# Setup stage: normalising the input rows in place before the PE transpose, and moving one weight split between engines

A Trainium2 kernel in raw Bass, reviewed for correctness before it was run.

## The reference

~~~python
import jax, jax.numpy as jnp
from jax import lax
import numpy as np
D_MODEL = 1024
BATCH = 1
SEQ = 1024
DEPTH = 1
MLSTM_HEADS = 4
MLSTM_HEAD_DIM = 256
MLSTM_WIDTH = MLSTM_HEADS * MLSTM_HEAD_DIM
MLSTM_CHUNK = 64
CONV_WIDTH = 4
ATTN_GROUPS = ((128, 1), (512, 4), (2048, 16))
N_GROUPS = len(ATTN_GROUPS)
HEADS_PER_GROUP = 4
ATTN_HEAD_DIM = 128
ATTN_HEADS = N_GROUPS * HEADS_PER_GROUP
ATTN_QKV_WIDTH = ATTN_HEADS * ATTN_HEAD_DIM
ATTN_OUT_WIDTH = HEADS_PER_GROUP * ATTN_HEAD_DIM
ROPE_DIM = ATTN_HEAD_DIM // 4
ROPE_THETA = 500000.0
EPS = 1e-6
IN_SPLITS = (MLSTM_WIDTH, MLSTM_WIDTH, MLSTM_WIDTH, MLSTM_WIDTH, MLSTM_HEADS, MLSTM_HEADS,
             ATTN_QKV_WIDTH, ATTN_QKV_WIDTH, ATTN_QKV_WIDTH, ATTN_OUT_WIDTH, D_MODEL, D_MODEL)
IN_WIDTH = sum(IN_SPLITS)
kernel_name = 'hybrid_mlstm_dilated_attn_block'
def rms_norm(x, gain):
    xf = x.astype(jnp.float32)
    y = xf * lax.rsqrt(jnp.mean(xf * xf, axis=-1, keepdims=True) + EPS)
    return (y * gain.astype(jnp.float32)).astype(x.dtype)
def causal_depthwise_conv(x, w, b):
    y = lax.conv_general_dilated(x, w[:, None, :], window_strides=(1,),
                                 padding=((CONV_WIDTH - 1, 0),),
                                 dimension_numbers=('NWC', 'WIO', 'NWC'),
                                 feature_group_count=x.shape[-1])
    return y + b
def partial_rotary(t, positions):
    half = ROPE_DIM // 2
    inv_freq = ROPE_THETA ** (-jnp.arange(half, dtype=jnp.float32) / half)
    ang = positions.astype(jnp.float32)[..., None] * inv_freq
    cos = jnp.cos(ang)[:, :, None, :]
    sin = jnp.sin(ang)[:, :, None, :]
    tr = t[..., :ROPE_DIM].astype(jnp.float32)
    x1, x2 = tr[..., :half], tr[..., half:]
    rot = jnp.concatenate([x1 * cos - x2 * sin, x2 * cos + x1 * sin], axis=-1)
    return jnp.concatenate([rot.astype(t.dtype), t[..., ROPE_DIM:]], axis=-1)
def mlstm_chunkwise(q, k, v, i_pre, f_pre):
    B, S, H, Dh = q.shape
    L = MLSTM_CHUNK
    NC = S // L
    f32 = jnp.float32
    def to_chunks(t):
        t = t.reshape((B, NC, L, H) + t.shape[3:])
        return jnp.moveaxis(t, (1, 3), (0, 2))
    qc = to_chunks(q.astype(f32))
    kc = to_chunks(k.astype(f32))
    vc = to_chunks(v.astype(f32))
    igc = to_chunks(i_pre.astype(f32))
    ac = jnp.cumsum(to_chunks(jax.nn.log_sigmoid(f_pre.astype(f32))), axis=-1)
    causal = jnp.tril(jnp.ones((L, L), dtype=bool))
    def step(carry, inp):
        C, n, m = carry
        qj, kj, vj, aj, ij = inp
        g = aj[..., -1]
        dmat = aj[..., :, None] - aj[..., None, :] + ij[..., None, :]
        dmat = jnp.where(causal, dmat, -jnp.inf)
        inter = aj + m[..., None]
        m_row = jnp.maximum(inter, jnp.max(dmat, axis=-1))
        w_intra = jnp.exp(dmat - m_row[..., None])
        w_inter = jnp.exp(inter - m_row)
        s = jnp.einsum('bhld,bhsd->bhls', qj, kj) * w_intra
        num = jnp.einsum('bhls,bhse->bhle', s, vj) + w_inter[..., None] * jnp.einsum('bhld,bhde->bhle', qj, C)
        den = jnp.sum(s, axis=-1) + w_inter * jnp.einsum('bhld,bhd->bhl', qj, n)
        h = num / jnp.maximum(jnp.abs(den), jnp.exp(-m_row))[..., None]
        w_state = g[..., None] - aj + ij
        m_new = jnp.maximum(g + m, jnp.max(w_state, axis=-1))
        decay = jnp.exp(g + m - m_new)
        kw = jnp.exp(w_state - m_new[..., None])[..., None] * kj
        C_new = decay[..., None, None] * C + jnp.einsum('bhld,bhle->bhde', kw, vj)
        n_new = decay[..., None] * n + jnp.sum(kw, axis=2)
        return (C_new, n_new, m_new), h
    init = (jnp.zeros((B, H, Dh, Dh), f32), jnp.zeros((B, H, Dh), f32), jnp.zeros((B, H), f32))
    _, hs = lax.scan(step, init, (qc, kc, vc, ac, igc))
    return hs.transpose(1, 0, 3, 2, 4).reshape(B, S, H, Dh)
def dilated_window_attention(q, k, v, window, dilation):
    B, S, H, Dh = q.shape
    span = window // dilation
    blk = span
    U = S // dilation
    nb = -(-U // blk)
    Up = nb * blk
    def strided(t):
        t = t.reshape(B, U, dilation, H, Dh).transpose(0, 3, 2, 1, 4)
        t = jnp.pad(t, ((0, 0), (0, 0), (0, 0), (0, Up - U), (0, 0)))
        return t.reshape(B, H, dilation, nb, blk, Dh)
    def with_prev(t):
        prev = jnp.pad(t, ((0, 0), (0, 0), (0, 0), (1, 0), (0, 0), (0, 0)))[:, :, :, :nb]
        return jnp.concatenate([prev, t], axis=4)
    qb = strided(q)
    kb = with_prev(strided(k))
    vb = with_prev(strided(v))
    scores = jnp.einsum('bhrnqd,bhrnkd->bhrnqk', qb, kb,
                        preferred_element_type=jnp.float32) * (Dh ** -0.5)
    p = jnp.arange(blk)[:, None]
    sk = jnp.arange(2 * blk)[None, :]
    delta = p + blk - sk
    band = (delta >= 0) & (delta <= span)
    key_u = jnp.arange(nb)[:, None, None] * blk - blk + sk[None]
    valid = band[None] & (key_u >= 0)
    scores = jnp.where(valid, scores, -jnp.inf)
    mx = jnp.max(scores, axis=-1, keepdims=True)
    e = jnp.exp(scores - mx)
    den = jnp.sum(e, axis=-1)
    out = jnp.einsum('bhrnqk,bhrnkd->bhrnqd', e, vb.astype(jnp.float32)) / den[..., None]
    lse = mx[..., 0] + jnp.log(den)
    out = out.reshape(B, H, dilation, Up, Dh)[:, :, :, :U].transpose(0, 3, 2, 1, 4).reshape(B, S, H, Dh)
    lse = lse.reshape(B, H, dilation, Up)[:, :, :, :U].transpose(0, 3, 2, 1).reshape(B, S, H)
    return out, lse
def setup_inputs(seed: int = 0) -> dict:
    key = jax.random.key(seed)
    ks = jax.random.split(key, 20)
    f32 = jnp.float32
    def nrm(k, shape, s):
        return jax.random.normal(k, shape, f32) * s
    x = nrm(ks[0], (BATCH, SEQ, D_MODEL), 1.0)
    c = nrm(ks[1], (BATCH, D_MODEL), 1.0)
    positions = (jax.random.randint(ks[2], (BATCH, 1), 0, 1024) + jnp.arange(SEQ)[None, :]).astype(jnp.int32)
    w_ada = nrm(ks[3], (DEPTH, D_MODEL, 3 * D_MODEL), D_MODEL ** -0.5)
    b_ada = nrm(ks[4], (DEPTH, 3 * D_MODEL), 0.02)
    g_norm = 1.0 + nrm(ks[5], (DEPTH, D_MODEL), 0.02)
    w_in = nrm(ks[6], (DEPTH, D_MODEL, IN_WIDTH), D_MODEL ** -0.5)
    b_igate = nrm(ks[7], (DEPTH, MLSTM_HEADS), 0.1)
    b_fgate = 3.0 + 3.0 * jax.random.uniform(ks[8], (DEPTH, MLSTM_HEADS), f32)
    w_conv = nrm(ks[9], (DEPTH, CONV_WIDTH, MLSTM_WIDTH), CONV_WIDTH ** -0.5)
    b_conv = nrm(ks[10], (DEPTH, MLSTM_WIDTH), 0.02)
    w_q_mlstm = nrm(ks[11], (DEPTH, MLSTM_HEADS, MLSTM_HEAD_DIM, MLSTM_HEAD_DIM), MLSTM_HEAD_DIM ** -0.5)
    w_k_mlstm = nrm(ks[12], (DEPTH, MLSTM_HEADS, MLSTM_HEAD_DIM, MLSTM_HEAD_DIM), MLSTM_HEAD_DIM ** -0.5)
    g_mlstm_head = 1.0 + nrm(ks[13], (DEPTH, MLSTM_HEADS, MLSTM_HEAD_DIM), 0.02)
    skip_mlstm = 1.0 + nrm(ks[14], (DEPTH, MLSTM_WIDTH), 0.02)
    w_out_mlstm = nrm(ks[15], (DEPTH, MLSTM_WIDTH, D_MODEL), MLSTM_WIDTH ** -0.5)
    w_out_attn = nrm(ks[16], (DEPTH, ATTN_OUT_WIDTH, D_MODEL), ATTN_OUT_WIDTH ** -0.5)
    w_out = nrm(ks[17], (DEPTH, D_MODEL, D_MODEL), D_MODEL ** -0.5)
    g_final = 1.0 + nrm(ks[18], (D_MODEL,), 0.02)
    return {'x': x, 'c': c, 'positions': positions, 'w_ada': w_ada, 'b_ada': b_ada,
            'g_norm': g_norm, 'w_in': w_in, 'b_igate': b_igate, 'b_fgate': b_fgate,
            'w_conv': w_conv, 'b_conv': b_conv, 'w_q_mlstm': w_q_mlstm, 'w_k_mlstm': w_k_mlstm,
            'g_mlstm_head': g_mlstm_head, 'skip_mlstm': skip_mlstm, 'w_out_mlstm': w_out_mlstm,
            'w_out_attn': w_out_attn, 'w_out': w_out, 'g_final': g_final}
def reference(x, c, positions, w_ada, b_ada, g_norm, w_in, b_igate, b_fgate, w_conv, b_conv,
              w_q_mlstm, w_k_mlstm, g_mlstm_head, skip_mlstm, w_out_mlstm, w_out_attn, w_out, g_final):
    B, S, _ = x.shape
    f32 = jnp.float32
    split_at = np.cumsum(IN_SPLITS)[:-1].tolist()
    for l in range(DEPTH):
        mod = jax.nn.silu(c) @ w_ada[l] + b_ada[l]
        shift, scale, gate = jnp.split(mod[:, None, :], 3, axis=-1)
        h = rms_norm(x, g_norm[l]) * (1.0 + scale) + shift
        proj = h @ w_in[l]
        xa, va, oa, za, ia, fa, qa, ka, vat, zb, ga, gb = jnp.split(proj, split_at, axis=-1)
        xc = jax.nn.silu(causal_depthwise_conv(xa, w_conv[l], b_conv[l]))
        xc_h = xc.reshape(B, S, MLSTM_HEADS, MLSTM_HEAD_DIM)
        q_m = jnp.einsum('bshd,hde->bshe', xc_h, w_q_mlstm[l])
        k_m = jnp.einsum('bshd,hde->bshe', xc_h, w_k_mlstm[l]) * (MLSTM_HEAD_DIM ** -0.5)
        v_m = va.reshape(B, S, MLSTM_HEADS, MLSTM_HEAD_DIM)
        h_m = mlstm_chunkwise(q_m, k_m, v_m, ia + b_igate[l], fa + b_fgate[l])
        h_m = jax.nn.sigmoid(oa.reshape(B, S, MLSTM_HEADS, MLSTM_HEAD_DIM).astype(f32)) * h_m
        h_m = rms_norm(h_m, g_mlstm_head[l]).reshape(B, S, MLSTM_WIDTH).astype(x.dtype)
        h_m = h_m + skip_mlstm[l] * xc
        y_m = (h_m * jax.nn.silu(za)) @ w_out_mlstm[l]
        qh = partial_rotary(qa.reshape(B, S, ATTN_HEADS, ATTN_HEAD_DIM), positions)
        kh = partial_rotary(ka.reshape(B, S, ATTN_HEADS, ATTN_HEAD_DIM), positions)
        vh = vat.reshape(B, S, ATTN_HEADS, ATTN_HEAD_DIM)
        outs = []
        lses = []
        for gi, (window, dilation) in enumerate(ATTN_GROUPS):
            sl = slice(gi * HEADS_PER_GROUP, (gi + 1) * HEADS_PER_GROUP)
            o_g, lse_g = dilated_window_attention(qh[:, :, sl], kh[:, :, sl], vh[:, :, sl], window, dilation)
            outs.append(o_g)
            lses.append(lse_g)
        wts = jax.nn.softmax(jnp.stack(lses, axis=0), axis=0)
        o_a = jnp.sum(wts[..., None] * jnp.stack(outs, axis=0), axis=0)
        o_a = o_a.reshape(B, S, ATTN_OUT_WIDTH).astype(x.dtype)
        y_a = (o_a * jax.nn.silu(zb)) @ w_out_attn[l]
        merged = jax.nn.sigmoid(ga) * y_m + jax.nn.sigmoid(gb) * y_a
        x = x + gate * (merged @ w_out[l])
    return rms_norm(x, g_final)
_drawn_inputs = setup_inputs
def setup_inputs(seed=0):
    import zlib
    import numpy as np
    out = dict(_drawn_inputs(seed))
    spreads = {}
    factors = {'g_norm': 3.55,
     'b_igate': 64.0,
     'b_conv': 5.349,
     'g_mlstm_head': 64.0,
     'skip_mlstm': 24.437,
     'g_final': 8.685}
    for name, (base, spread) in spreads.items():
        noise = np.random.default_rng([zlib.crc32(name.encode()), seed]).standard_normal(out[name].shape)
        drawn = base * np.exp(spread * noise) if base else spread * noise
        out[name] = __import__('jax').numpy.asarray(drawn.astype(out[name].dtype))
    for name, factor in factors.items():
        out[name] = (out[name] * factor).astype(out[name].dtype)
    return out
~~~

## The kernel before

This version passed the check below.

Parts that the change does not touch are left out, as marked.

~~~python
from contextlib import ExitStack
import numpy as np
import concourse.bass as bass
from concourse import mybir
F32, F32R, I32 = mybir.dt.float32, mybir.dt.float32r, mybir.dt.int32
ACT, ALU, AX = mybir.ActivationFunctionType, mybir.AluOpType, mybir.AxisListType
P = 128
D = 1024
S = 1024
KT = D // P
HALF = 512
HEADS, DH = 4, 256
NCH = S // P
GROUPS = 3
DIL = (1, 4, 16)
ROPE, THETA = 32, 500000.0
EPS = 1e-6
NEG = -1e30
SCALE = 128.0 ** -0.5
KSCALE = DH ** -0.5
MAIN = 18
CHUNKS = MAIN + 1
FOLD = 2
MERGE0 = HEADS * CHUNKS
XA, VA, OA, QKV, ZA, ZB = 0, 2, 4, 6, 15, 17
TOKEN_BANKS = {VA: (2, 3, 4, 5), OA: (0, 1, 6, 7)}
AHEAD = 4
NADA = 5
BY_DVE = (0, 1, 6, 7)
BY_ACT = tuple(t for t in range(NCH) if t not in BY_DVE)
PI = float(np.pi)
# ... lines 32 to 56 left out
def build(nc, a, out):
    with ExitStack() as top:
        def sem(name):
            return top.enter_context(nc.semaphore(name))
        def sb(name, shape, dt=F32, ctx=top):
            return ctx.enter_context(nc.sbuf_tensor(name, shape, dt))
        def dram(name, shape):
            return nc.dram_tensor(name, shape, F32, kind="Internal").ap()
        ps = top.enter_context(nc.psum_tensor("banks", [P, 8, HALF], F32))
# ... lines 66 to 111 left out
        small_in, pos_in, g_ready, gate_read, x2_split, acc_out = (sem(n) for n in ("small_in", "pos_in", "g_ready", "gate_read", "x2_split", "acc_out"))
        def first_weights(sp, q):
            if q >= 2:
                sp.wait_ge(w_split, q + 1)
            sp.dma_start(ring["wraw"][:, q % 2, :], a["w_all"][q]).then_inc(w_in[q % 2], 16)
        stages = [setup(nc, a, sem, ps, locals()), mix(nc, a, sem, ps, locals()), merge(nc, a, sem, ps, locals()), finish(nc, a, out, sem, ps, locals())]
        block = top.enter_context(nc.Block())
# ... lines 119 to 126 left out
        @block.tensor
        def _(pe):
            for stage in stages:
                stage["tensor"](pe)
        @block.scalar
        def _(act):
            for stage in stages:
                stage["scalar"](act)
        @block.vector
        def _(dve):
            for stage in stages:
                stage["vector"](dve)
def buffers(sb, ctx, table):
    return {name: sb(name, shape, dt, ctx) for name, shape, dt in table}
RING = [("wraw", [P, 2, D], F32), ("whi", [P, 2, D], F32R), ("wlo", [P, 2, D], F32R)]
SETTING = [
    ("s_wada", [P, NADA, D], F32),
    ("s_gw_raw", [P, KT, 64], F32), ("s_gw_hi", [P, KT, 64], F32R), ("s_gw_lo", [P, KT, 64], F32R),
    ("s_gn", [P, KT], F32), ("s_bc", [P, 2 * KT], F32), ("s_ms", [P, 3, KT], F32), ("s_xs", [P, 6, KT], F32),
    ("s_apart", [P, 432], F32),
    ("s_x2_hi", [P, D], F32R), ("s_x2_lo", [P, D], F32R),
    ("s_xnT", [P, KT, S], F32), ("s_crow", [P, 3, D], F32), ("s_sq", [P, D], F32), ("s_scale", [P, NCH, P], F32),
]
GATING = [("g_apart", [P, 17464], F32), ("g_rows", [HEADS, 6, S], F32), ("g_between", [P, 2136], F32), ("g_starts", [HEADS, S], F32)]
STREAM = [
    ("qa", [P, 2, 2, S], F32),
    ("num1", [P, S], F32),
]
MIXING = [
    ("v1", [P, NCH, DH + 2], F32), ("og", [P, NCH, DH], F32),
    ("hc", [P, HEADS, 4, NCH], F32), ("gr", [P, P], F32), ("dec", [P, HEADS, NCH], F32),
    ("turn", [P, 2, 3 + S], F32),
    ("cv", [P, S], F32), ("sg", [P, S], F32), ("xc", [P, 2, S], F32),
    ("fold", [P, 2, 2, DH], F32R),
    ("sw", [P, 2, P], F32), ("kw", [P, 2, DH], F32), ("cst", [P, 2, DH + 1], F32),
    ("hin", [P, DH + 1], F32), ("hnb", [P, DH + 1], F32), ("small", [P, 4], F32), ("vr", [P, 6, NCH], F32),
    ("sm", [P, 2, 2, 2 * P], F32), ("pT", [P, 2, 2, P], F32), ("nm", [P, 2, 2], F32), ("acc", [P, D], F32), ("part", [P, HALF], F32),
    ("num0", [P, S], F32), ("ew", [P, NCH, P], F32), ("qm", [P, 2, S], F32), ("vt", [P, NCH, P], F32), ("szb", [P, S], F32),
    ("st", [P, GROUPS, NCH, 2], F32), ("ct", [P, GROUPS, NCH, 2], F32), ("cw", [P, 4, GROUPS, NCH], F32),
    ("hpa", [P, HEADS, 2, 8], F32), ("cosT", [ROPE, S], F32), ("sinT", [ROPE, S], F32),
    ("rc", [ROPE, 2], F32), ("gb", [P, 2], F32), ("mprev", [HEADS, NCH], F32), ("wlast", [HEADS, NCH], F32), ("halfpi", [P, 1], F32),
    ("cc", [P, 2, KT], F32),
]
FINISHING = [
    ("m_hi", [P, 2, KT, P], F32R), ("m_lo", [P, 2, KT, P], F32R),
    ("gate", [P, D], F32), ("gf", [P, D], F32),
    ("bg", [P, D], F32), ("ones", [P, P], F32), ("x_rows", [P, 2, D], F32), ("y", [P, 2, D], F32), ("yg", [P, 2, D], F32),
    ("junk", [P, D], F32), ("row_stats", [P, 2, 7], F32),
]
def setup(nc, a, sem, ps, T):
    ident, zero, one, band, diag = T["ident"], T["zero"], T["one"], T["band"], T["diag"]
    h_hi, h_lo, x_raw = T["h_hi"], T["h_lo"], T["raw_lo"]
    m = T["mixing"]
    rc, gb, mprev, halfpi, cc = (m[n] for n in ("rc", "gb", "mprev", "halfpi", "cc"))
    starts = T["gating"]["g_starts"]
    wraw, whi, wlo = (T["ring"][n] for n in ("wraw", "whi", "wlo"))
    tile_in, w_in, w_split, pool_s, proj = (T[n] for n in ("tile_in", "w_in", "w_split", "pool_s", "proj"))
    small_in, pos_in, g_ready, x2_split = (T[n] for n in ("small_in", "pos_in", "g_ready", "x2_split"))
    wada, gw_raw, gw_hi, gw_lo, gn, bc, ms, xs, _, x2_hi, x2_lo, xnT, crow, sq, scale = T["setting"].values()
    c_in, gw_in = sem("c_in"), sem("gw_in")
    ada_in = [sem(f"ada_in{j}") for j in range(NADA)]
    ada_used, gw_split, consts, setup_s = sem("ada_used"), sem("gw_split"), T["consts"], sem("pool_setup")
    c_sig, c_silu, x_warm, x_sq, x_var, x_root, x_scale, x_turned, x_kept = \
        (sem(n) for n in ("c_sig", "c_silu", "x_warm", "x_sq", "x_var", "x_root", "x_scale", "x_turned", "x_kept"))
    ms_ready, h_full, h_high, h_low, x2_high, dve_s = (sem(n) for n in ("ms_ready", "h_full", "h_high", "h_low", "x2_high", "dve_setup"))
    def turn_bank(t):
        return 2 + 2 * (t % 3)
    def sync(sp):
        sp.dma_start(crow[:, 0, :], a["c_row"].broadcast_to([P, D])).then_inc(c_in, 16)
        sp.dma_start(cc[:, 0, :], a["c_cols"]).then_inc(c_in, 16)
        T["first_weights"](sp, 0)
        for t in range(NCH):
            sp.dma_start(x_raw[:, t, :], a["x"][t * P:(t + 1) * P, :]).then_inc(tile_in[t], 16)
        for j in range(2 * KT):
            if j == 2:
                sp.dma_start(gw_raw[:], a["w_gates"].rearrange("p (k c) -> p k c", k=KT)).then_inc(gw_in, 16)
                T["first_weights"](sp, 1)
                sp.dma_start(m["hpa"][:], a["head_params"]).then_inc(T["hp_in"], 16)
            if j >= NADA:
                sp.wait_ge(ada_used, j - NADA + 1)
            sp.dma_start(wada[:, j % NADA, :], a["w_ada_cols"][j]).then_inc(ada_in[j % NADA], 16)
            if j in (6, 8):
                T["first_weights"](sp, j // 2 - 1)
    def gpsimd(pool):
        nc.gpsimd.memset(zero[:], 0.0).then_inc(setup_s, 1)
        nc.gpsimd.memset(ident[:], 0.0).then_inc(setup_s, 1)
        nc.gpsimd.memset(band[:], 0.0).then_inc(setup_s, 1)
        nc.gpsimd.memset(diag[:], 0.0).then_inc(setup_s, 1)
        nc.gpsimd.memset(halfpi[:], PI / 2).then_inc(setup_s, 1)
        nc.gpsimd.memset(starts[:], 1.0).then_inc(setup_s, 1)
        nc.gpsimd.memset(mprev[:], 0.0).then_inc(setup_s, 1)
        pool.wait_ge(setup_s, 7)
        nc.gpsimd.affine_select(out=ident[:], in_=ident[:], compare_op=ALU.not_equal, fill=1.0, base=0,
                                pattern=[[-1, P]], channel_multiplier=1).then_inc(consts, 1)
        nc.gpsimd.affine_select(out=band[:, 0:P], in_=band[:, 0:P], compare_op=ALU.is_ge, fill=NEG, base=0,
                                pattern=[[1, P]], channel_multiplier=-1).then_inc(consts, 1)
        nc.gpsimd.affine_select(out=band[:, P:], in_=band[:, P:], compare_op=ALU.is_ge, fill=NEG, base=0,
                                pattern=[[-1, P]], channel_multiplier=1).then_inc(consts, 1)
        nc.gpsimd.affine_select(out=diag[:], in_=diag[:], compare_op=ALU.is_ge, fill=NEG, base=0,
                                pattern=[[-1, P]], channel_multiplier=1).then_inc(consts, 1)
        nc.gpsimd.memset(starts[:, 0::P], 0.0).then_inc(consts, 1)
        nc.gpsimd.memset(one[:], 1.0).then_inc(consts, 1)
        pool.wait_ge(consts, 6)
        nc.gpsimd.memset(diag[64:128, 0:64], NEG).then_inc(consts, 1)
        pool.wait_ge(consts, 7)
        pool.sem_inc(w_split, 2)
        def weights(q):
            pool.wait_ge(w_in[q], 16)
            nc.gpsimd.tensor_tensor(whi[:, q, :], wraw[:, q, :], zero[:].broadcast_to([P, D]), ALU.add).then_inc(pool_s, 1)
            pool.wait_ge(pool_s, q + 1)
            nc.gpsimd.tensor_tensor(wlo[:, q, :], wraw[:, q, :], whi[:, q, :].bitcast(F32), ALU.subtract).then_inc(w_split, 1)
        weights(0)
        pool.wait_ge(x_scale, NCH)
        weights(1)
        pool.wait_ge(gw_in, 16)
        nc.gpsimd.tensor_tensor(gw_hi[:], gw_raw[:], zero[:].unsqueeze(2).broadcast_to([P, KT, 64]), ALU.add).then_inc(gw_split, 1)
        pool.wait_ge(gw_split, 1)
        nc.gpsimd.tensor_tensor(gw_lo[:], gw_raw[:], gw_hi[:].bitcast(F32), ALU.subtract).then_inc(gw_split, 1)
    def scalar(act):
        for b in range(2):
            act.sem_inc(T["kept"][b], 1)
        A = nc.scalar.activation
        act.dma_start(gn[:], a["g_cols"]).then_inc(small_in, 16)
        act.dma_start(bc[:], a["b_cols"]).then_inc(small_in, 16)
        act.dma_start(gb[:], a["gate_bias"]).then_inc(small_in, 16)
        act.dma_start(rc[:], a["rope_const"]).then_inc(small_in, 16)
        act.wait_ge(c_in, 32)
        A(crow[:, 1, :], crow[:, 0, :], ACT.Sigmoid).then_inc(c_sig, 1)
        A(cc[:, 1, :], cc[:, 0, :], ACT.Sigmoid).then_inc(c_sig, 1)
        def root(b):
            act.wait_ge(x_var, b + 1)
            A(xs[:, 2, 4 * b:4 * b + 4], xs[:, 1, 4 * b:4 * b + 4], ACT.Abs_reciprocal_sqrt).then_inc(x_root, 1)
        def square(t):
            act.wait_ge(tile_in[t], 16)
            if t > BY_ACT[0]:
                act.wait_ge(x_sq, t - BY_ACT[0])
            A(sq[:], x_raw[:, t, :], ACT.Square, accum_out=xs[:, 0, t:t + 1]).then_inc(x_sq, 1)
        def keep_turned(t):
            act.wait_ge(x_turned, t + 1)
            for h in range(2):
                A(xnT[:, 4 * h:4 * h + 4, t * P:(t + 1) * P], ps[:, turn_bank(t) + h, :].rearrange("p (k c) -> p k c", k=4),
                  ACT.Copy).then_inc(x_kept, 1)
        def high(k, part):
            act.wait_ge(ms_ready, k + 1)
            A(h_hi[:, k, part], xnT[:, k, part], ACT.Identity, scale=ms[:, 0, k:k + 1], bias=ms[:, 1, k:k + 1]).then_inc(h_high, 1)
        act.wait_ge(consts, 7)
        A(xs[:, 2, 7:8], one[:], ACT.Abs_reciprocal_sqrt).then_inc(x_warm, 1)
        act.wait_ge(x_warm, 1)
        act.dma_start(m["szb"][0:ROPE, :].bitcast(I32), a["positions"].partition_broadcast(ROPE)).then_inc(pos_in, 16)
        for t in BY_ACT:
            square(t)
            if t == NCH // 2 - 1:
                root(0)
        for t in range(NCH):
            if t == NCH // 2 - 1:
                root(1)
            if t == NCH - 2:
                act.wait_ge(x_kept, NCH)
                high(0, slice(0, HALF))
            keep_turned(t)
        act.wait_ge(x_kept, 2 * NCH)
        for k in range(KT):
            high(k, slice(0, S) if k else slice(HALF, S))
            act.wait_ge(h_high, k + 2)
            A(xnT[:, k, :], xnT[:, k, :], ACT.Identity, scale=ms[:, 0, k:k + 1], bias=ms[:, 1, k:k + 1]).then_inc(h_full, 1)
        act.wait_ge(w_in[0], 32)
        A(x2_hi[:], wraw[:, 0, :], ACT.Copy).then_inc(x2_high, 1)
    def vector(dve):
        step = Steps(dve, dve_s)
        v = nc.vector
        for s, n in ((T["ua_done"], 1), (T["out_used"], 4), (T["masked"], 1)):
            dve.sem_inc(s, n)
        dve.wait_ge(c_sig, 2)
        v.tensor_tensor(crow[:, 1, :], crow[:, 0, :], crow[:, 1, :], ALU.mult).then_inc(c_silu, 1)
        v.tensor_tensor(cc[:, 1, :], cc[:, 0, :], cc[:, 1, :], ALU.mult).then_inc(c_silu, 1)
        def row_scales(b):
            part = slice(4 * b, 4 * b + 4)
            var, r, w = xs[:, 1, part], xs[:, 2, part], xs[:, 4, part]
            dve.wait_ge(x_sq, sum(t < 4 * b + 4 for t in BY_ACT))
            v.tensor_scalar(var, xs[:, 0, part], 1.0 / D, EPS, ALU.mult, ALU.add).then_inc(x_var, 1)
            dve.wait_ge(x_root, b + 1)
            for out in (xs[:, 3, part], xs[:, 5, part]):
                step(v.scalar_tensor_tensor(w, r, -0.5, r, ALU.mult, ALU.mult))
                step(v.tensor_tensor(w, w, var, ALU.mult))
                step(v.scalar_tensor_tensor(out, w, 1.5, r, ALU.add, ALU.mult))
                r = out
            for t in range(4 * b, 4 * b + 4):
                v.tensor_scalar(scale[:, t, :], ident[:], xs[:, 5, t:t + 1], None, ALU.mult).then_inc(x_scale, 1)
        def modulation(k):
            for j in (2, 1):
                n = 2 * k + 2 - j
                dve.wait_ge(ada_in[n % NADA], 16 * (n // NADA + 1))
                if n:
                    dve.wait_ge(ada_used, n)
                v.tensor_tensor_reduce(crow[:, 2, :], wada[:, n % NADA, :], crow[:, 1, :], 1.0,
                                       bc[:, (j - 1) * KT + k:(j - 1) * KT + k + 1], ALU.mult, ALU.add, ms[:, j, k:k + 1])\
                    .then_inc(ada_used, 1)
            dve.wait_ge(ada_used, 2 * k + 2)
            v.scalar_tensor_tensor(ms[:, 0, k:k + 1], ms[:, 2, k:k + 1], 1.0, gn[:, k:k + 1], ALU.add, ALU.mult).then_inc(ms_ready, 1)
        def square(t):
            dve.wait_ge(tile_in[t], 16)
            step(v.tensor_tensor_reduce(crow[:, 2, :], x_raw[:, t, :], x_raw[:, t, :], 1.0, 0.0, ALU.mult, ALU.add, xs[:, 0, t:t + 1]))
        dve.wait_ge(consts, 1)
        for b in range(2):
            for t in BY_DVE:
                if t // 4 == b:
                    square(t)
            row_scales(b)
        dve.wait_ge(c_silu, 2)
        dve.wait_ge(small_in, 64)
        modulation(0)
        for k in range(KT):
            if k + 1 < KT:
                modulation(k + 1)
            dve.wait_ge(h_full, k + 1)
            v.tensor_tensor(h_lo[:, k, :], xnT[:, k, :], h_hi[:, k, :].bitcast(F32), ALU.subtract).then_inc(h_low, 1)
        dve.wait_ge(x2_high, 1)
        v.tensor_tensor(x2_lo[:], wraw[:, 0, :], x2_hi[:].bitcast(F32), ALU.subtract).then_inc(x2_split, 1)
    def tensor(pe):
        t_ = nc.tensor
        def keep_busy(n):
            for _ in range(n):
                t_.transpose(ps[:, 0, 0:P], ident[:], ident[:])
        pe.sem_inc(proj, 4)
        pe.wait_ge(consts, 1)
        keep_busy(8)
        for t in range(NCH // 2):
            pe.wait_ge(tile_in[t], 16)
            keep_busy(8)
        for t in range(NCH):
            if t == NCH // 2:
                for late in range(NCH // 2, NCH):
                    pe.wait_ge(tile_in[late], 16)
                    keep_busy(4)
            pe.wait_ge(x_scale, t + 1)
            if t >= 3:
                pe.wait_ge(x_kept, 2 * t - 4)
            for d in range(KT):
                mm = t_.matmul(ps[:, turn_bank(t) + d // 4, (d % 4) * P:(d % 4 + 1) * P], x_raw[:, t, d * P:(d + 1) * P], scale[:, t, :],
                               start=True, stop=True)
            mm.then_inc(x_turned, 1)
        for k in range(KT):
            cols = slice(k * P, (k + 1) * P)
            parts = ((whi[:, 0, cols], wlo[:, 0, cols], ps[:, 0:2, :]), (whi[:, 1, cols], wlo[:, 1, cols], ps[:, 6:8, :]),
                     (gw_hi[:, k, :], gw_lo[:, k, :], ps[0:64, 4:6, :]))
            def by_high(j, h):
                w_hi, w_lo, to = parts[j]
                hi = h_hi[:, k, h * HALF:(h + 1) * HALF]
                t_.matmul(to[:, h, :], w_hi, hi, start=(k == 0), stop=False)
                t_.matmul(to[:, h, :], w_lo, hi, start=False, stop=False)
            if k == 0:
                pe.wait_ge(w_split, 3)
                pe.wait_ge(h_high, 1)
                by_high(0, 0)
                pe.wait_ge(h_high, 2)
                by_high(0, 1)
                pe.wait_ge(x_kept, 2 * NCH)
                for j in (1, 2):
                    pe.wait_ge(*((w_split, 4), (gw_split, 2))[j - 1])
                    for h in range(2):
                        by_high(j, h)
# ... lines 388 to 398 left out
    return {"sync": sync, "gpsimd": gpsimd, "tensor": tensor, "scalar": scalar, "vector": vector}
def three_pass(t_, out, w_hi, w_lo, x_hi, x_lo, first, last):
    t_.matmul(out, w_hi, x_hi, start=first, stop=False)
    t_.matmul(out, w_hi, x_lo, start=False, stop=False)
    return t_.matmul(out, w_lo, x_hi, start=False, stop=last)
def mix(nc, a, sem, ps, T):
# ... lines 405 to 446 left out
    STATS = (1, 4, 2)
# ... lines 448 to 450 left out
    def sync(sp):
        def load(q):
            sp.wait_ge(w_split, q + 1)
            sp.dma_start(wraw[:, q % 2, :], a["w_all"][q]).then_inc(w_in[q % 2], 16)
        def turn_gates():
            sp.wait_ge(rows_ready, 4)
# ... lines 457 to 463 left out
        def load_gate(j):
            if j:
                sp.wait_ge(acc_used, j)
            sp.dma_start(part[:], a["w_ada_gate"][j // 2 * P:(j // 2 + 1) * P, j % 2 * HALF:(j % 2 + 1) * HALF]).then_inc(acc_in, 16)
        def save_stats(i, g):
            sp.wait_ge(exp_done, i * 24 + 8 * g + 8)
# ... lines 470 to 511 left out
    def gpsimd(pool):
        pool.wait_ge(x2_split, 1)
        pool.sem_inc(w_split, 1)
        for i in range(HEADS):
            for p in range(3 if i == 0 else 0, CHUNKS + (2 if i == HEADS - 1 else 0)):
                q = i * CHUNKS + p
                hi = slot_of(i, p)
                pool.wait_ge(w_high, q - 2)
                nc.gpsimd.tensor_tensor(wlo[:, hi, :], wraw[:, q % 2, :], whi[:, hi, :].bitcast(F32), ALU.subtract).then_inc(w_split, 1)
    def blocks(g, tile):
        return 2 if (g == 0 and tile > 0) or (g == 1 and tile % 2 == 1) else 1
    def tensor(pe):
        t_ = nc.tensor
        for i in range(0, HEADS):
            def project(n, h):
                pe.wait_ge(w_split, chunk(i, n) + 3)
                pe.wait_ge(kept[h], i * MAIN + n + 1)
                for k in range(KT):
# ... lines 530 to 536 left out
            def project_tokens(n, h):
                pe.wait_ge(w_split, chunk(i, n) + 3)
                w_hi, w_lo = (x2_hi[:], x2_lo[:]) if (i, n) == (0, VA) else (whi[:, n % 2, :], wlo[:, n % 2, :])
                if (i, n, h) == (0, VA, 1):
# ... lines 541 to 561 left out
            def fold_weights():
                pe.wait_ge(w_split, fold_chunk(i) + 3)
                pe.wait_ge(p_kept, i * 12 + 1)
                pe.wait_ge(pv_kept, i * 12 + 1)
# ... lines 566 to 659 left out
            for n in range(2 if i == 0 else 0, MAIN):
# ... lines 661 to 665 left out
                if n == 6 and i == 0:
                    pe.wait_ge(gr_in, 16)
                    t_.transpose(M2[:, 0:P], gr[:], ident[:]).then_inc(hc_turned, 1)
                if n == 5:
                    head_q()
# ... lines 671 to 684 left out
    def scalar(act):
        A = nc.scalar.activation
        act.sem_inc(qk_kept, 2)
        act.sem_inc(pv_kept, 1)
        for i in range(0, HEADS):
# ... lines 690 to 718 left out
            def weights_high(q, to, free):
                act.wait_ge(proj, free)
                act.wait_ge(w_in[q % 2], (q // 2 + 1) * 16)
                A(whi[:, to, :], wraw[:, q % 2, :], ACT.Copy).then_inc(w_high, 1)
            def fold_next():
                weights_high(fold_chunk(i), 0, product_done(i, 0, 1))
# ... lines 725 to 728 left out
            def gate_rows():
                act.wait_ge(gate_read, 1)
                act.wait_ge(small_in, 64)
                A(rows[:, 2, :], ps[32:32 + HEADS, 4:6, :], ACT.Abs, bias=gb[32:32 + HEADS, 1:2]).then_inc(gate_abs, 1)
                A(rows[:, 0, :], ps[0:HEADS, 4:6, :], ACT.Identity, bias=gb[0:HEADS, 0:1]).then_inc(gate_abs, 1)
            def gate_logs():
                act.wait_ge(gate_abs, 2)
                A(rows[:, 2, :], rows[:, 2, :], ACT.Exp, scale=-1.0).then_inc(gate_ls, 1)
                act.wait_ge(gate_ls, 1)
                A(rows[:, 2, :], rows[:, 2, :], ACT.Ln, bias=1.0).then_inc(gate_ls, 1)
            def rope_tables():
                act.wait_ge(rope_arg, 1)
                act.wait_ge(consts, 7)
                A(sinT[:], szb[0:ROPE, :], ACT.Sin).then_inc(rope_abs, 1)
                A(num1[0:ROPE, :], szb[0:ROPE, :], ACT.Abs).then_inc(rope_abs, 1)
                act.wait_ge(rope_abs, 2)
                A(cosT[:], num1[0:ROPE, :], ACT.Sin, scale=-1.0, bias=halfpi[0:ROPE, :]).then_inc(rope_abs, 1)
            def o_sigmoid(h):
                act.wait_ge(summed, i * 4 + h + 3)
# ... lines 748 to 760 left out
            def xc_high(q):
                act.wait_ge(xc_done, i * 2 + q + 1)
                A(xc_hi[:, q, :], xc[:, q, :], ACT.Copy).then_inc(xc_high_done, 1)
            def fold_high():
                act.wait_ge(proj, fold_done(i))
                A(fold[:, 0].rearrange("p d e -> p (d e)"), A1, ACT.Copy, scale=KSCALE).then_inc(fold_split, 1)
            def head_keep():
                act.wait_ge(ua_done, i + 1)
                for j in range(4):
                    e, h = j // 2, j % 2
                    act.wait_ge(qk_out, i * 4 + j + 1)
                    A(qm[:, e, h * HALF:(h + 1) * HALF], (M0, M1)[h], ACT.Copy).then_inc(qk_kept, 1)
            def head_decays():
                act.wait_ge(hc_turned, 1)
                turned = M2[:, 0:P].rearrange("p (h q c) -> p h q c", h=HEADS, q=4)
                A(hc[:, :, 0, :], turned[:, :, 0, :], ACT.Copy).then_inc(hc_done, 1)
                A(hc[:, :, 1:4, :], turned[:, :, 1:4, :], ACT.Exp).then_inc(hc_done, 1)
                act.wait_ge(dec_in, 16)
# ... lines 779 to 785 left out
            def inter(c):
# ... lines 787 to 790 left out
                if c:
                    A(hin[:], M2[:, 0:DH + 1], ACT.Copy, scale=hc[:, i, 1, c:c + 1]).then_inc(inter_kept, 1)
                act.wait_ge(gated, i * 8 + c + 1)
                A(hin[:, 0:DH], og[:, c, :], ACT.Square, accum_out=vr[:, 0, c:c + 1]).then_inc(squares, 1)
            def rstd():
                act.wait_ge(var_done, i + 1)
                A(vr[:, 2, :], vr[:, 1, :], ACT.Ln).then_inc(act_s, 1)
                act.wait_ge(act_s, i + 1)
                A(vr[:, 3, :], vr[:, 2, :], ACT.Exp, scale=-0.5).then_inc(ln_done, 1)
            def attend(g, x):
                if x >= 2:
                    s = x - 2
                    act.wait_ge(pv_out, i * 12 + 4 * g + s + 1)
                    if g == 2 and s == 0:
                        act.wait_ge(sw_done, i * 16 + 16)
                    A(num[g][:, 2 * P * s:2 * P * (s + 1)], A2[:, 0:2 * P], ACT.Copy).then_inc(pv_kept, 1)
                if x < 4:
                    act.wait_ge(max_done, i * 12 + 4 * g + x + 1)
# ... lines 809 to 876 left out
    def vector(dve):
# ... lines 878 to 880 left out
        dve.wait_ge(g_ready, 2)
        v.tensor_scalar(row(3), ps[32:32 + HEADS, 4:6, :], gb[32:32 + HEADS, 1:2], 0.0, ALU.add, ALU.min).then_inc(gate_read, 1)
        v.memset(v1[:, :, DH:DH + 2], 1.0).then_inc(ready, 1)
        v.memset(turn[:, :, 0:3], 0.0).then_inc(ready, 1)
# ... lines 885 to 888 left out
        def gate_sums():
            dve.wait_ge(gate_read, 1)
            dve.wait_ge(gate_ls, 2)
            dve.wait_ge(consts, 7)
            step(v.tensor_tensor(row(3), row(3), row(2), ALU.subtract))
            step(v.tensor_tensor_scan(row(5), starts[:], row(3), 0.0, ALU.mult, ALU.add))
# ... lines 895 to 898 left out
            v.tensor_copy(wlast[:], row(1)[:, P - 1::P]).then_inc(rows_ready, 1)
            v.tensor_scalar(row(2), row(2), -1.0, None, ALU.mult).then_inc(rows_ready, 1)
            v.tensor_tensor(row(0), row(0), row(5), ALU.subtract).then_inc(rows_ready, 1)
            dve.wait_ge(rows_ready, 3)
            v.tensor_tensor(by_chunk(3), by_chunk(0), by_chunk(4)[:, :, P - 1:P].broadcast_to([HEADS, NCH, P]), ALU.add)\
# ... lines 904 to 917 left out
        def gate_part(j):
# ... lines 919 to 923 left out
            else:
                v.tensor_scalar(to, part[:], cc[:, 1, 0:1], None, ALU.mult).then_inc(acc_used, 1)
        step = Steps(dve, dve_s)
        for i in range(0, HEADS):
# ... lines 928 to 946 left out
            def xc_low(q):
                dve.wait_ge(xc_high_done, i * 2 + q + 1)
                v.tensor_tensor(xc_lo[:, q, :], xc[:, q, :], xc_hi[:, q, :].bitcast(F32), ALU.subtract).then_inc(xc_split, 1)
            def fold_low():
                dve.wait_ge(fold_split, i * 2 + 1)
                v.scalar_tensor_tensor(fold[:, 1].rearrange("p d e -> p (d e)"), A1, KSCALE,
                                       fold[:, 0].rearrange("p d e -> p (d e)").bitcast(F32), ALU.mult, ALU.subtract).then_inc(fold_split, 1)
            def intra_args():
                dve.wait_ge(e_in, (i + 1) * 16)
# ... lines 956 to 973 left out
            def weigh(c):
# ... lines 975 to 978 left out
                v.tensor_tensor(sw[:, c % 2, :], M0[:, 0:P], ew[:, c, :], ALU.mult).then_inc(sw_done, 1)
                v.tensor_scalar(kw[:, c % 2, :], M0[:, P:P + DH], hc[:, i, 3, c:c + 1], None, ALU.mult).then_inc(sw_done, 1)
            def head_out(c):
                if c == 0:
# ... lines 983 to 1029 left out
            def attend(g, x):
# ... lines 1031 to 1034 left out
                if x < 4:
# ... lines 1036 to 1042 left out
                    dve.wait_ge(masked, i * 24 + 8 * g + 2 * x + 3)
                    v.tensor_scalar(nm[:, x % 2, :], st[:, g, 2 * x:2 * x + 2, 0], -1.0, None, ALU.mult).then_inc(max_done, 1)
                if 1 <= x <= 4:
                    dve.wait_ge(p_turned, i * 12 + 4 * g + x)
# ... lines 1047 to 1054 left out
            def weigh_groups():
# ... lines 1056 to 1059 left out
                step(v.tensor_tensor(top, top, mx[:, 2, :], ALU.max))
                v.tensor_tensor(ex, mx, top.unsqueeze(1).broadcast_to([P, GROUPS, NCH]), ALU.subtract).then_inc(ct_arg, 1)
                dve.wait_ge(ct_exp, i + 1)
                step(v.tensor_tensor(pr, ex, dn, ALU.mult))
# ... lines 1064 to 1139 left out
def merge(nc, a, sem, ps, T):
# ... lines 1141 to 1147 left out
    KA = HEADS
    KB = KT + KA
    Q0 = MERGE0
    SPLIT0, PROJ0 = 2 + Q0, 4 + 2 * Q0
    GATES_DONE = PROJ0 + 2 * (gates_at(KT - 1) + 2)
    dve_s, sig_done = sem("dve_merge"), T["sig_done"]
    width = lambda l: KA * P if l >= 4 and l % 2 == 1 and (l >= 28 or l % 4 == 1) else D
    def sync(sp):
        ahead = a["w_all"][Q0 + 5:Q0 + 29].rearrange("(t j) p c -> t j p c", j=8)
        def load(l):
            sp.wait_ge(w_split, Q0 + l + 1)
            sp.dma_start(raw[:, l % 2, 0:width(l)], a["w_all"][Q0 + l, :, 0:width(l)]).then_inc(w_in[l % 2], 16)
        sp.wait_ge(um_out[0], 16 * HEADS + 16)
        sp.wait_ge(um_out[1], 16 * HEADS + 16)
# ... lines 1162 to 1170 left out
        for t in range(0, KT // 2 - 1):
            for l in range(5, 13):
                sp.wait_ge(w_split, t * 8 + (Q0 + l + 1))
                sp.dma_start(raw[:, l % 2, 0:width(l)], ahead[bass.ds(t, 1), l - 5, :, 0:width(l)].rearrange("o p c -> (o p) c"))\
                  .then_inc(w_in[l % 2], 16)
        load(29)
        load(30)
# ... lines 1178 to 1181 left out
    def gpsimd(pool):
        def split(l, at):
            n = width(l)
            pool.wait_ge(proj, 2 * at + (PROJ0 - 2))
            pool.wait_ge(w_in[l % 2], 8 * at + (8 * (Q0 - l % 2) + 16))
            nc.gpsimd.tensor_tensor(whi[:, l % 2, 0:n], raw[:, l % 2, 0:n], zero[:].broadcast_to([P, n]), ALU.add).then_inc(pool_s, 1)
            pool.wait_ge(pool_s, at + 1)
            nc.gpsimd.tensor_tensor(wlo[:, l % 2, 0:n], raw[:, l % 2, 0:n], whi[:, l % 2, 0:n].bitcast(F32), ALU.subtract)\
              .then_inc(w_split, 1)
        for l in range(2, 4):
            split(l, l)
# ... lines 1193 to 1197 left out
    def tensor(pe):
        def product(l, at, j, bank_free, k0, kn, x_hi, x_lo, x_done=None):
            pe.wait_ge(w_split, at + (SPLIT0 + 1))
            for h in range(2):
                bank_free(h)
# ... lines 1203 to 1237 left out
    def scalar(act):
        A = nc.scalar.activation
        def sigmoids(m, b, j, at):
            for h in range(2):
                act.wait_ge(proj, 2 * at + (PROJ0 + h + 1))
                A(qa[:, b, j, h * HALF:(h + 1) * HALF], ps[:, 2 * j + h, :], ACT.Sigmoid).then_inc(sig_done, 1)
        def split_high(ks):
            for k in ks:
                if k == 4:
                    act.wait_ge(T["ua_done"], HEADS + 1)
                act.wait_ge(tile_in[k], 32 if k < KT else 16)
                A(b_hi[:, k, :], b_raw[:, k, :], ACT.Copy).then_inc(b_hi_done, 1)
        act.sem_inc(mg_out, 16)
        for j, ks in enumerate((range(0), range(0, 4), range(4, 8), range(8, 12))):
# ... lines 1252 to 1259 left out
        for k in range(KT):
# ... lines 1261 to 1263 left out
            act.wait_ge(tile_in[k], 48)
            A(h_hi[:, k, :], raw_lo[:, k, :], ACT.Copy).then_inc(w_hi_done, 1)
        act.wait_ge(merged_half, 4 * KT + 4)
        act.dma_start(mg_d[KT - 1], mg[:]).then_inc(mg_out, 16)
    def vector(dve):
        v = nc.vector
        def merge_tile(m, b, at):
            for h in range(2):
# ... lines 1272 to 1275 left out
                if h == 0:
                    dve.wait_ge(mg_out, 16 * m + 16)
                v.tensor_tensor(mg[:, tok], sa, ps[:, 4 + h, :], ALU.mult).then_inc(dve_s, 1)
                v.tensor_tensor(sc, sc, ps[:, 6 + h, :], ALU.mult).then_inc(merged_half, 1)
                dve.wait_ge(dve_s, 2 * m + (h + 1))
                dve.wait_ge(merged_half, 4 * m + (2 * h + 5))
                v.tensor_tensor(mg[:, tok], mg[:, tok], sc, ALU.add).then_inc(merged_half, 1)
        def w_out_low(ks):
            for k in ks:
                dve.wait_ge(w_hi_done, k + 1)
                v.tensor_tensor(h_lo[:, k, :], raw_lo[:, k, :], h_hi[:, k, :].bitcast(F32), ALU.subtract).then_inc(w_lo_done, 1)
        dve.sem_inc(merged_half, 4)
        dve.sem_inc(T["added"], 4)
        for k in range(KB):
            dve.wait_ge(b_hi_done, k + 1)
            v.tensor_tensor(b_lo[:, k, :], b_raw[:, k, :], b_hi[:, k, :].bitcast(F32), ALU.subtract).then_inc(b_lo_done, 1)
        for t in range(0, KT // 2 - 1):
            for b in range(2):
# ... lines 1294 to 1299 left out
def finish(nc, a, out, sem, ps, T):
# ... lines 1301 to 1313 left out
    PER = 16
    BRANCH_DONE = 4 + 2 * (MERGE0 + branches_at(KT - 1) + 1)
    def sync(sp):
# ... lines 1317 to 1323 left out
        for t in range(0, NCH // 2):
            for b in range(2):
                rows = slice((t * 2 + b) * P, (t * 2 + b + 1) * P)
                sp.wait_ge(y_left, t * 2 + b + 1)
                sp.dma_start(out[rows, 0:HALF], y[:, b, 0:HALF]).then_inc(y_out[b], 16)
                sp.wait_ge(y_right, t * 2 + b + 1)
                sp.dma_start(out[rows, HALF:], y[:, b, HALF:]).then_inc(y_out[b], 16)
        for b in range(2):
            sp.wait_ge(y_out[b], 32 * (NCH // 2) + 32)
    def gpsimd(pool):
# ... lines 1334 to 1344 left out
        pool.wait_ge(m_in[0], 16)
        split(0, slice(0, KT - 1), mr[:, 0, 0:KT - 1], 1).then_inc(m_part, 1)
        pool.wait_ge(merged_half, 4 * KT + 2)
        split(0, slice(KT - 1, KT), mg[:, 0:P].unsqueeze(1), 2).then_inc(m_split, 1)
        pool.wait_ge(m_in[1], 16)
        split(1, slice(0, KT - 1), mr[:, 1, 0:KT - 1], 3).then_inc(m_part, 1)
        split(1, slice(KT - 1, KT), mg[:, P:2 * P].unsqueeze(1), 4).then_inc(m_split, 1)
        pool.wait_ge(mg_out, 16 * KT + 16)
        pool.wait_ge(m_part, 2)
        for t in range(1, NCH // 2):
            for b in range(2):
# ... lines 1356 to 1358 left out
                pool.wait_ge(m_in[b], t * 16 + 16)
                split(b, slice(0, KT), mr[:, b], t * 2 + (b + 3)).then_inc(m_split, 1)
    def tensor(pe):
        pe.wait_ge(sig_done, 4 * KT)
# ... lines 1363 to 1381 left out
    def scalar(act):
        A = nc.scalar.activation
# ... lines 1384 to 1434 left out
def kernel(**inputs):
# ... lines 1436 to 1482 left out
    rope = np.stack([np.tile(freq, 2), np.repeat([-1.0, 1.0], half)], 1).astype(np.float32)
# ... lines 1484 to 1494 left out
    for k, v in arrays.items():
        feed["in_" + k] = np.ascontiguousarray(v)
        aps[k] = nc.dram_tensor("in_" + k, v.shape, mybir.dt.from_np(v.dtype), kind="ExternalInput").ap()
    out = nc.dram_tensor("out_rows", (S, D), F32, kind="ExternalOutput").ap()
# ... lines 1499 to 1502 left out
~~~

## The change

The setup stage used to build one diagonal scale matrix per token tile and let a matmul scale and transpose `x` together. Now the Vector engine multiplies each row of `x_raw` by its reciprocal root mean square in place, and the Tensor engine does a plain transpose against `ident`, which frees the `s_scale` buffer. The high half of the second weight chunk is rounded on the Scalar engine between two tile evacuations, so that GpSimd only has to form the low half. The second weight load is issued ahead of the gate weights, and the first modulated half tile is produced once all tiles have been turned.

~~~diff
--- before.py
+++ after.py
@@ -144,9 +144,9 @@
     ("s_gw_raw", [P, KT, 64], F32), ("s_gw_hi", [P, KT, 64], F32R), ("s_gw_lo", [P, KT, 64], F32R),
     ("s_gn", [P, KT], F32), ("s_bc", [P, 2 * KT], F32), ("s_ms", [P, 3, KT], F32), ("s_xs", [P, 6, KT], F32),
     ("s_apart", [P, 432], F32),
     ("s_x2_hi", [P, D], F32R), ("s_x2_lo", [P, D], F32R),
-    ("s_xnT", [P, KT, S], F32), ("s_crow", [P, 3, D], F32), ("s_sq", [P, D], F32), ("s_scale", [P, NCH, P], F32),
+    ("s_xnT", [P, KT, S], F32), ("s_crow", [P, 3, D], F32), ("s_sq", [P, D], F32),
 ]
 GATING = [("g_apart", [P, 17464], F32), ("g_rows", [HEADS, 6, S], F32), ("g_between", [P, 2136], F32), ("g_starts", [HEADS, S], F32)]
 STREAM = [
     ("qa", [P, 2, 2, S], F32),
@@ -181,14 +181,14 @@
     starts = T["gating"]["g_starts"]
     wraw, whi, wlo = (T["ring"][n] for n in ("wraw", "whi", "wlo"))
     tile_in, w_in, w_split, pool_s, proj = (T[n] for n in ("tile_in", "w_in", "w_split", "pool_s", "proj"))
     small_in, pos_in, g_ready, x2_split = (T[n] for n in ("small_in", "pos_in", "g_ready", "x2_split"))
-    wada, gw_raw, gw_hi, gw_lo, gn, bc, ms, xs, _, x2_hi, x2_lo, xnT, crow, sq, scale = T["setting"].values()
+    wada, gw_raw, gw_hi, gw_lo, gn, bc, ms, xs, _, x2_hi, x2_lo, xnT, crow, sq = T["setting"].values()
     c_in, gw_in = sem("c_in"), sem("gw_in")
     ada_in = [sem(f"ada_in{j}") for j in range(NADA)]
     ada_used, gw_split, consts, setup_s = sem("ada_used"), sem("gw_split"), T["consts"], sem("pool_setup")
-    c_sig, c_silu, x_warm, x_sq, x_var, x_root, x_scale, x_turned, x_kept = \
-        (sem(n) for n in ("c_sig", "c_silu", "x_warm", "x_sq", "x_var", "x_root", "x_scale", "x_turned", "x_kept"))
+    c_sig, c_silu, x_warm, x_sq, x_var, x_root, x_norm, x_turned, x_kept = \
+        (sem(n) for n in ("c_sig", "c_silu", "x_warm", "x_sq", "x_var", "x_root", "x_norm", "x_turned", "x_kept"))
     ms_ready, h_full, h_high, h_low, x2_high, dve_s = (sem(n) for n in ("ms_ready", "h_full", "h_high", "h_low", "x2_high", "dve_setup"))
     def turn_bank(t):
         return 2 + 2 * (t % 3)
     def sync(sp):
@@ -198,10 +198,10 @@
         for t in range(NCH):
             sp.dma_start(x_raw[:, t, :], a["x"][t * P:(t + 1) * P, :]).then_inc(tile_in[t], 16)
         for j in range(2 * KT):
             if j == 2:
+                T["first_weights"](sp, 1)
                 sp.dma_start(gw_raw[:], a["w_gates"].rearrange("p (k c) -> p k c", k=KT)).then_inc(gw_in, 16)
-                T["first_weights"](sp, 1)
                 sp.dma_start(m["hpa"][:], a["head_params"]).then_inc(T["hp_in"], 16)
             if j >= NADA:
                 sp.wait_ge(ada_used, j - NADA + 1)
             sp.dma_start(wada[:, j % NADA, :], a["w_ada_cols"][j]).then_inc(ada_in[j % NADA], 16)
@@ -235,10 +235,11 @@
             nc.gpsimd.tensor_tensor(whi[:, q, :], wraw[:, q, :], zero[:].broadcast_to([P, D]), ALU.add).then_inc(pool_s, 1)
             pool.wait_ge(pool_s, q + 1)
             nc.gpsimd.tensor_tensor(wlo[:, q, :], wraw[:, q, :], whi[:, q, :].bitcast(F32), ALU.subtract).then_inc(w_split, 1)
         weights(0)
-        pool.wait_ge(x_scale, NCH)
-        weights(1)
+        pool.wait_ge(x_norm, NCH)
+        pool.wait_ge(pool_s, 2)
+        nc.gpsimd.tensor_tensor(wlo[:, 1, :], wraw[:, 1, :], whi[:, 1, :].bitcast(F32), ALU.subtract).then_inc(w_split, 1)
         pool.wait_ge(gw_in, 16)
         nc.gpsimd.tensor_tensor(gw_hi[:], gw_raw[:], zero[:].unsqueeze(2).broadcast_to([P, KT, 64]), ALU.add).then_inc(gw_split, 1)
         pool.wait_ge(gw_split, 1)
         nc.gpsimd.tensor_tensor(gw_lo[:], gw_raw[:], gw_hi[:].bitcast(F32), ALU.subtract).then_inc(gw_split, 1)
@@ -279,13 +280,14 @@
                 root(0)
         for t in range(NCH):
             if t == NCH // 2 - 1:
                 root(1)
-            if t == NCH - 2:
-                act.wait_ge(x_kept, NCH)
-                high(0, slice(0, HALF))
+            if t == NCH // 2:
+                act.wait_ge(w_in[1], 16)
+                A(whi[:, 1, :], wraw[:, 1, :], ACT.Copy).then_inc(pool_s, 1)
             keep_turned(t)
         act.wait_ge(x_kept, 2 * NCH)
+        high(0, slice(0, HALF))
         for k in range(KT):
             high(k, slice(0, S) if k else slice(HALF, S))
             act.wait_ge(h_high, k + 2)
             A(xnT[:, k, :], xnT[:, k, :], ACT.Identity, scale=ms[:, 0, k:k + 1], bias=ms[:, 1, k:k + 1]).then_inc(h_full, 1)
@@ -298,9 +300,9 @@
             dve.sem_inc(s, n)
         dve.wait_ge(c_sig, 2)
         v.tensor_tensor(crow[:, 1, :], crow[:, 0, :], crow[:, 1, :], ALU.mult).then_inc(c_silu, 1)
         v.tensor_tensor(cc[:, 1, :], cc[:, 0, :], cc[:, 1, :], ALU.mult).then_inc(c_silu, 1)
-        def row_scales(b):
+        def normalise(b):
             part = slice(4 * b, 4 * b + 4)
             var, r, w = xs[:, 1, part], xs[:, 2, part], xs[:, 4, part]
             dve.wait_ge(x_sq, sum(t < 4 * b + 4 for t in BY_ACT))
             v.tensor_scalar(var, xs[:, 0, part], 1.0 / D, EPS, ALU.mult, ALU.add).then_inc(x_var, 1)
@@ -310,9 +312,9 @@
                 step(v.tensor_tensor(w, w, var, ALU.mult))
                 step(v.scalar_tensor_tensor(out, w, 1.5, r, ALU.add, ALU.mult))
                 r = out
             for t in range(4 * b, 4 * b + 4):
-                v.tensor_scalar(scale[:, t, :], ident[:], xs[:, 5, t:t + 1], None, ALU.mult).then_inc(x_scale, 1)
+                v.tensor_scalar(x_raw[:, t, :], x_raw[:, t, :], xs[:, 5, t:t + 1], None, ALU.mult).then_inc(x_norm, 1)
         def modulation(k):
             for j in (2, 1):
                 n = 2 * k + 2 - j
                 dve.wait_ge(ada_in[n % NADA], 16 * (n // NADA + 1))
@@ -325,14 +327,13 @@
             v.scalar_tensor_tensor(ms[:, 0, k:k + 1], ms[:, 2, k:k + 1], 1.0, gn[:, k:k + 1], ALU.add, ALU.mult).then_inc(ms_ready, 1)
         def square(t):
             dve.wait_ge(tile_in[t], 16)
             step(v.tensor_tensor_reduce(crow[:, 2, :], x_raw[:, t, :], x_raw[:, t, :], 1.0, 0.0, ALU.mult, ALU.add, xs[:, 0, t:t + 1]))
-        dve.wait_ge(consts, 1)
         for b in range(2):
             for t in BY_DVE:
                 if t // 4 == b:
                     square(t)
-            row_scales(b)
+            normalise(b)
         dve.wait_ge(c_silu, 2)
         dve.wait_ge(small_in, 64)
         modulation(0)
         for k in range(KT):
@@ -357,14 +358,14 @@
             if t == NCH // 2:
                 for late in range(NCH // 2, NCH):
                     pe.wait_ge(tile_in[late], 16)
                     keep_busy(4)
-            pe.wait_ge(x_scale, t + 1)
+            pe.wait_ge(x_norm, t + 1)
             if t >= 3:
                 pe.wait_ge(x_kept, 2 * t - 4)
             for d in range(KT):
-                mm = t_.matmul(ps[:, turn_bank(t) + d // 4, (d % 4) * P:(d % 4 + 1) * P], x_raw[:, t, d * P:(d + 1) * P], scale[:, t, :],
-                               start=True, stop=True)
+                mm = t_.transpose(ps[:, turn_bank(t) + d // 4, (d % 4) * P:(d % 4 + 1) * P], x_raw[:, t, d * P:(d + 1) * P],
+                                  ident[:])
             mm.then_inc(x_turned, 1)
         for k in range(KT):
             cols = slice(k * P, (k + 1) * P)
             parts = ((whi[:, 0, cols], wlo[:, 0, cols], ps[:, 0:2, :]), (whi[:, 1, cols], wlo[:, 1, cols], ps[:, 6:8, :]),
~~~

## The check

The check is the build for the chip, then a run in the instruction-level simulator with its race detector on. The run must end, and the outputs must be finite and agree with the reference within bounds. The ways it can end:

A. it passes
B. a data race: two accesses to the same memory (SBUF, PSUM or DRAM) that nothing orders, a PSUM bank conflict among them
C. a semaphore race: a wait that different increments can meet, or an increment or clear that is not ordered with a wait and can change what the wait sees
D. deadlock or hang: instructions wait on each other for ever, whether the build finds the cycle, the simulator stops, or the run times out
E. NaN or inf turns up in an output or on the way
F. wrong values: finite, but they differ from the reference by more than the check allows
G. a read of memory that was never written or still holds another tile's data, or an access out of bounds
H. the build refuses the kernel: no space, an operand or instruction that the hardware rules do not allow, or a check of the builder such as low-precision accumulation
I. the chip stops the program with an error

## The review, before the run

**In-place `x_raw`.** Its readers before the overwrite are the squares.
- DVE squares tiles 0, 1, 6 and 7 itself, each through `step`.
- ACT squares 2, 3, 4 and 5. `normalise(0)` waits `x_sq` >= 2 (tiles 2, 3) and writes tiles 0–3. `normalise(1)` waits 4 and writes 4–7.
- PE reads tile t after `x_norm` >= t+1, and only DVE increments `x_norm`, in order.
- `h_lo`, which seems to share this memory, is written only after `h_full`, hence after `x_kept` reaches 16. Safe.

**Transpose.** The old product was x_blockᵀ · diag(scale), and the new one is x_blockᵀ of scaled rows. Shape, bank and fp32 dtype are unchanged. `ident` is covered by PE's own `pe.wait_ge(consts, 1)`. DVE no longer reads `ident` here, so dropping its wait is harmless; `gate_sums` waits for `consts` 7 itself.

**PSUM.** `turn_bank` cycles over three bank pairs. At t=3 PE waits `x_kept` >= 2, meaning both halves of tile 0. The first products, those of `whi[:, 0]` and `wlo[:, 0]`, go to banks 0 and 1, outside the turning banks.

**SBUF.** `s_scale` was the last SETTING entry, so the other SETTING offsets do not move. Less memory overlaps the later buffers. `g_starts` already lay beyond SETTING.

**Moved `high(0, first half)`.** It still precedes the second half, so `h_high` counts 1, 2, … as PE expects. It now follows `x_kept` >= 16.

**Deadlock.** ACT waits `w_in[1]` >= 16 at t=4. SP issues that load at j=2, before any `ada_used` wait. Pool waits for `x_norm` = 8, which needs squares and roots. `first_weights(3)` waits `w_split` >= 4, which is 2 + 1 + 1. No cycle found.

**`wraw[:, 1]` and `whi[:, 1]`.** Pool no longer waits on `w_in[1]` itself. It inherits that through ACT's increment, because `pool.wait_ge(pool_s, 2)` needs both increments. ACT's Copy into F32R is the same form as `weights_high`. Safe.

**`pool_s`, the least trusted place.** This semaphore had one producer, Pool, in program order. Now it has two:
- Pool: `tensor_tensor(whi[:, 0, :], ...).then_inc(pool_s, 1)`, followed by `pool.wait_ge(pool_s, q + 1)`, which is >= 1.
- ACT: `A(whi[:, 1, :], wraw[:, 1, :], ACT.Copy).then_inc(pool_s, 1)`.

The total stays 2, so `wait_ge(pool_s, 2)` and merge's waits from 3 upwards are right. The wait for 1 is the trouble. Either increment satisfies it, and it is meant to prove that `whi[:, 0]` is finished before `wlo[:, 0]` reads it.

Is ACT's increment ordered after Pool's first one? ACT's path has waits on `c_in`, `consts`, `x_warm`, `tile_in`, `x_sq`, `x_var`, `x_turned` and `w_in[1]`.
- `consts` 7 comes before Pool's split, so it proves nothing about it.
- `x_turned` comes from PE, which by then has waited only on `consts`, `tile_in`, `x_norm` and `x_kept`.
- `x_norm` comes from DVE, which waits on `c_sig`, `tile_in`, `x_sq` and `x_root`.
- `w_in[1]` belongs to an SP load with no `w_split` wait, since q < 2.

Nothing leads back to Pool's `whi[:, 0]` write or to its wait. If `w_in[0]` arrived late, ACT could raise `pool_s` to 1 first, and Pool would subtract before its own rounding was known complete.

In likely timing Pool comes first by microseconds, so values would be right, but a detector works on ordering. `fold_split` also has increments from two engines, yet there DVE waits for ACT's increment before adding its own. That chain is missing here. A separate semaphore for the ACT copy would close it.

**Numerics.** The fp32 multiply precedes the transpose with the same twice-refined root; no meaningful change.

Chances: A 0.19, B 0.06, C 0.68, D 0.02, E 0.01, F 0.01, G 0.01, H 0.02, I 0.00.
Forecast: C.

## The result

The version failed with a semaphore race.

~~~text
SemaphoreRace: Activation (I-9276) increments semaphore 119:pool_split from 1 to 2 and is not ordered after Pool (I-557)'s wait for it >= 1, which can be met by Pool (I-555) (incremented it to 1) and also by this update: on hardware the wait may pass after either.
~~~

## The repair

A later version passed the same check. Against the failing version:

~~~diff
--- before.py
+++ after.py
@@ -276,18 +276,19 @@
         act.dma_start(m["szb"][0:ROPE, :].bitcast(I32), a["positions"].partition_broadcast(ROPE)).then_inc(pos_in, 16)
         for t in BY_ACT:
             square(t)
             if t == NCH // 2 - 1:
                 root(0)
         for t in range(NCH):
             if t == NCH // 2 - 1:
                 root(1)
             if t == NCH // 2:
+                act.wait_ge(w_split, 3)
                 act.wait_ge(w_in[1], 16)
                 A(whi[:, 1, :], wraw[:, 1, :], ACT.Copy).then_inc(pool_s, 1)
             keep_turned(t)
         act.wait_ge(x_kept, 2 * NCH)
         high(0, slice(0, HALF))
         for k in range(KT):
             high(k, slice(0, S) if k else slice(HALF, S))
             act.wait_ge(h_high, k + 2)
             A(xnT[:, k, :], xnT[:, k, :], ACT.Identity, scale=ms[:, 0, k:k + 1], bias=ms[:, 1, k:k + 1]).then_inc(h_full, 1)
~~~

## Why

The fault is that `pool_s` gained a second producer while a wait on its first value stayed in place. In the failing version Pool runs `weights(0)`:

- `nc.gpsimd.tensor_tensor(whi[:, q, :], wraw[:, q, :], ...).then_inc(pool_s, 1)` with q = 0;
- `pool.wait_ge(pool_s, q + 1)`, so the wait is for >= 1;
- the subtraction into `wlo[:, 0, :]`, which reads `whi[:, 0, :]` and raises `w_split`.

ACT, at t = 4 of its second tile loop, runs `A(whi[:, 1, :], wraw[:, 1, :], ACT.Copy).then_inc(pool_s, 1)`. Before the change both setup increments came from Pool, in program order around that wait, so the value 1 had one meaning. Now either engine's increment can produce it.

In the message the semaphore is called `pool_split`. Its shape matches these lines. Pool's increment made it 1, Pool's wait asks for >= 1, and ACT's increment took it from 1 to 2. Among the printed lines this is the only wait on `pool_s` for 1. The other setup wait is for 2, and the waits in `merge` start at 3. The instruction numbers themselves cannot be tied to lines except through these values.

In the simulated run Pool came first, as "from 1 to 2" shows. The tool objects because nothing forces that. ACT reaches its copy through `c_in`, `consts`, `x_warm`, `tile_in`, `x_sq`, `x_var`, `x_turned` and `w_in[1]`. `consts` reaches 7 before Pool enters `weights(0)`. The others lead back to SP, DVE, PE and ACT, and in the lines shown those engines do not wait for Pool's split up to that point. So ACT's increment is not ordered after Pool's wait.

The total was never wrong. `pool.wait_ge(pool_s, 2)` needs both increments whichever comes first.

The repair is one line, `act.wait_ge(w_split, 3)`, placed before the ACT copy. The count is as follows:

- Pool does `pool.sem_inc(w_split, 2)`, which makes 2.
- The subtraction into `wlo[:, 0, :]` makes 3.
- The next Pool increment comes from `wlo[:, 1, :]`, which stands behind `pool.wait_ge(pool_s, 2)` and so behind the ACT copy itself.

Thus, among the printed increments, 3 can be reached only by the first subtraction, which Pool issues after its wait for `pool_s` >= 1. ACT's increment now follows that wait along a chain of real events. When Pool waits for 1, only Pool can have supplied it.

This is a cure and not a silencing of the check. The ambiguous arrival is impossible rather than merely unlikely.

The new wait closes no cycle. In code order `weights(0)` stands before Pool's `pool.wait_ge(x_norm, NCH)`, and it needs only `consts`, `w_in[0]` and Pool's own increment. The load behind `w_in[0]` has no wait of its own.

Everything else in the change stayed in the version that passed: the in-place scaling of `x_raw`, the transpose against `ident`, the removal of `s_scale`, the moved `high` call and the earlier weight load. None of it belongs to the fault. A separate semaphore for the ACT copy would also remove the double meaning (not run), but Pool's wait for 2 would have to move to it, and the waits in `merge`, which count ACT's increment, would have to be lowered by one.

The evidence does not show the increments ever arriving in the bad order, nor what the added wait costs in time.

## On a chip

Harm on a chip is possible in principle but not shown: if ACT's increment came first, Pool's wait would no longer prove that `whi[:, 0, :]` had landed before the subtraction reads it, and a stale read would give a wrong `wlo[:, 0, :]`. The Trainium skill's "GPSIMD Engine Reference" says consecutive Pool instructions are no barrier between cores, but here each core reads back only the partitions it wrote, a case which that warning does not cover. The order of the increments rests on the code and the tool message; actual damage rests on nothing shown.

## The review in hindsight

The review was right, in letter and in cause. The deciding step was to ask of the wait for 1, rather than of the total, who can meet it: "Either increment satisfies it, and it is meant to prove that `whi[:, 0]` is finished before `wlo[:, 0]` reads it." It then listed the waits on ACT's path, traced `consts`, `x_turned`, `x_norm` and `w_in[1]` back to their producers, and found nothing that led to Pool's first split.

It also separated likely timing from ordering. It expected Pool to come first, and the message's "from 1 to 2" agrees.

Its proposed remedy was a separate semaphore, while the repair kept the shared one and used the existing `w_split` count. The repair supplies the missing order; a separate semaphore would instead remove the double meaning, and would need the later counts on `pool_s` changed, which the review did not say. Only the repair was run.

## What to carry to other kernels

When an increment moves to another engine but keeps its semaphore, recheck every wait on a lower value, not just the final total. For each such wait, ask whether the moved increment could help to meet it, and look for a chain of waits that puts that increment after the wait has passed. If there is none, one cure is to make the new producer wait on something raised only after the old wait; then count that second semaphore to see that the value has a single source, and check that the new wait closes no cycle. A run in which the increments happened to arrive in the intended order did not satisfy the detector.
